# A change to a kernel

A Trainium2 kernel in Tile. Each change is traced through the code before it is run; then its result is given, and at the end why.

## The inputs

From the reference program:

~~~python
D_MODEL = 1024
BATCH = 1
SEQ = 512
DEPTH = 2
N_MIXERS = 2
N_HEADS = 16
HEAD_DIM = D_MODEL // N_HEADS
Q_BLOCK = 128
CONV_WIDTH = 3
D_FF = 4 * D_MODEL
PLE_DIM = 256
N_ATTN = (DEPTH + 1) // 2
N_CONV = DEPTH // 2
RMS_EPS = 1e-6
NEG_INF = -1e30
kernel_name = "fox_shortconv_hybrid_trunk"
_drawn_inputs = setup_inputs
def setup_inputs(seed: int = 0) -> dict:
    key = jax.random.key(seed)
    ks = jax.random.split(key, 14)
    f32 = jnp.float32
    nrm = lambda k, shape, scale: jax.random.normal(k, shape, f32) * scale
    x = jax.random.normal(ks[0], (BATCH, SEQ, D_MODEL), f32)
    p = jax.random.normal(ks[1], (DEPTH, BATCH, SEQ, PLE_DIM), f32)
    norm_g = 1.0 + nrm(ks[2], (DEPTH, 6, D_MODEL), 0.05)
    w_attn_in = nrm(ks[3], (N_ATTN, D_MODEL, 3 * D_MODEL + N_HEADS), D_MODEL ** -0.5)
    b_forget = 2.0 + nrm(ks[4], (N_ATTN, N_HEADS), 0.5)
    w_attn_out = nrm(ks[5], (N_ATTN, D_MODEL, D_MODEL), D_MODEL ** -0.5)
    w_conv_in = nrm(ks[6], (N_CONV, D_MODEL, 3 * D_MODEL), D_MODEL ** -0.5)
    conv_w = nrm(ks[7], (N_CONV, CONV_WIDTH, D_MODEL), CONV_WIDTH ** -0.5)
    w_conv_out = nrm(ks[8], (N_CONV, D_MODEL, D_MODEL), D_MODEL ** -0.5)
    w_mlp_up = nrm(ks[9], (DEPTH, D_MODEL, D_FF), D_MODEL ** -0.5)
    w_mlp_down = nrm(ks[10], (DEPTH, D_FF, D_MODEL), D_FF ** -0.5)
    w_ple_proj = nrm(ks[11], (DEPTH, PLE_DIM, D_MODEL), PLE_DIM ** -0.5)
    w_ple_gate = nrm(ks[12], (DEPTH, D_MODEL, D_MODEL), D_MODEL ** -0.5)
    return {"x": x, "p": p, "norm_g": norm_g, "w_attn_in": w_attn_in,
            "b_forget": b_forget, "w_attn_out": w_attn_out, "w_conv_in": w_conv_in,
            "conv_w": conv_w, "w_conv_out": w_conv_out, "w_mlp_up": w_mlp_up,
            "w_mlp_down": w_mlp_down, "w_ple_proj": w_ple_proj, "w_ple_gate": w_ple_gate}
def setup_inputs(seed=0):
    import zlib
    import numpy as np
    out = dict(_drawn_inputs(seed))
    spreads = {}
    factors = {}
    for name, (base, spread) in spreads.items():
        noise = np.random.default_rng([zlib.crc32(name.encode()), seed]).standard_normal(out[name].shape)
        drawn = base * np.exp(spread * noise) if base else spread * noise
        out[name] = __import__('jax').numpy.asarray(drawn.astype(out[name].dtype))
    for name, factor in factors.items():
        out[name] = (out[name] * factor).astype(out[name].dtype)
    return out
~~~

## The kernel

This version passes the check below. Parts that the changes do not touch are left out, as marked.

~~~python
from contextlib import ExitStack
import concourse.bass as bass
import concourse.tile as tile
from concourse import mybir
from concourse._compat import with_exitstack
from concourse.masks import make_identity
F32 = mybir.dt.float32
F32R = mybir.dt.float32r
AF = mybir.ActivationFunctionType
ALU = mybir.AluOpType
PSUM = bass.MemoryType.PSUM
DRAM = bass.MemoryType.DRAM
P = 128
D = 1024
S = 512
H = 16
HD = 64
FF = 4096
KT = D // P
NB = S // P
EPS = 1e-6
NEG = -1e30
PUT_OFF = 46000
LAG = 2
AHEAD = 2
PAGES = 70
RAWS = 14
LEAD = 1
V_CHUNKS = ((0, 512), (768, 272), (512, 256))
SOON = 8
O_SOON = 1
FEW = 4
BLOCKS = ((0, 0), (1, 0), (0, 1), (1, 1), (2, 1), (3, 1), (2, 0), (3, 0))
EARLY = 4
TURNED = 2
BY_HAND = 2
LEFT = 10
LATE = 0
PRODUCTS = {
    1: ("A11", "B11"), 2: ("A12", "B21"), 3: ("S4", "B22"), 4: ("A22", "T4"),
    5: ("S1", "T1"), 6: ("S2", "T2"), 7: ("S3", "T3"),
}
STEPS = (1, 2, 4, 5, 6, 7, 3)
SEVENS = "cb"
QUARTERS = ("A11", "A12", "S2", "S1", "S3", "S4", "A22")
ON_POOL = ('S3', 'S4')
class Pair:
    def __init__(self, hi, lo):
        self.hi, self.lo = hi, lo
    def at(self, view):
        return Pair(view(self.hi), view(self.lo))
@with_exitstack
def trunk(ctx: ExitStack, tc, x, pT, g, gT, wv, wqk, bf, wo, wci, wcq, cw, wco, wup, wdn, wpp, wpg, out):
    nc = tc.nc
    pool = lambda name, bufs, **k: ctx.enter_context(tc.tile_pool(name=name, bufs=bufs, **k))
# ... lines 56 to 62 left out
    def page(name, dtype=F32):
        return pages.tile([P, S], dtype, tag="pg", name=name)
    def bank(name):
        return psum.tile([P, S], F32, tag="ps", name=name)
    def stat(name, n=1, dtype=F32):
        return small.tile([P, n], dtype, tag=f"st{n}", name=name, bufs=32 if n == 1 else 8)
    ident = consts.tile([P, P], F32, tag="ident", name="ident")
    make_identity(nc, ident)
    junk = consts.tile([P, S], F32, tag="junk", name="junk")
    neg_half = consts.tile([P, 1], F32, tag="neg_half", name="neg_half")
    nc.gpsimd.memset(neg_half, -0.5)
    loads, order, where, ready, fetched, begun = [], [], {}, {}, [], [0]
    derived, recipes = {}, {}
    last_norm = []
    def plan(key, src):
        where[key] = len(order)
        order.append((key, len(loads)))
        loads.append(src)
    def plan_sums(key, forms, quarters, sums):
        at = {}
        for name, src in quarters:
            at[name] = len(loads)
            loads.append(src)
        for name in forms:
            where[(*key, *name)] = len(order)
            order.append(((*key, *name), at.get(name, key)))
        recipes[key] = at, sums
    def plan_down(l, gr):
        plan_sums(
# ... lines 92 to 94 left out
                ((name, p), wdn[l, c, 4 * gr + 2 * p + r])
                for name, r, c in (("B11", 0, 0), ("B21", 1, 0), ("B12", 0, 1), ("B22", 1, 1))
                for p in range(2)
            ],
            [
                ((name, p), (a, p), (b, p), ALU.subtract)
                for p in range(2)
                for name, a, b in (("T1", "B12", "B11"), ("T3", "B22", "B12"),
                                   ("T2", "B22", "T1"), ("T4", "B21", "T2"))
            ],
        )
    def plan_sevens(key, srcs):
        plan_sums(
            key,
            [(f,) for f in QUARTERS],
            [((name,), src) for name, src in zip(("A11", "A12", "A21", "A22"), srcs)],
            [
                ((name,), (a,), (b,), op)
                for name, a, b, op in (
                    ("S1", "A21", "A22", ALU.add), ("S2", "S1", "A11", ALU.subtract),
                    ("S3", "A11", "A21", ALU.subtract), ("S4", "A12", "S2", ALU.subtract),
                )
            ],
        )
    def fetch(upto):
        while len(fetched) < min(upto, len(loads)):
            n = len(fetched)
            raw = raws.tile([P, S], F32, tag="raw", name=f"raw{n}")
            fetched.append(raw)
            src = loads[n]
            nc.sync.dma_start(raw[:, : src.shape[-1]], src)
    def derive(key):
        at, sums = recipes.pop(key)
        fetch(max(at.values()) + 1)
        B = {name: fetched[n][:, :S] for name, n in at.items()}
        for name, a, b, op in sums:
            t = page("_".join(str(u) for u in (*key, *name)))
            derived[(*key, *name)] = t
            B[name] = t[:, :S]
            ins = nc.gpsimd.tensor_tensor(out=B[name], in0=B[a], in1=B[b], op=op)
            if last_norm:
                tc.add_manual_dep(
                    ins.ins, last_norm.pop().ins.name,
                    mybir.DependencyInfo(mybir.DependencyClass.Sync, mybir.DependencyReason.DATA),
                )
    def prepare(upto, lows=None):
        while begun[0] < min(upto, len(order)):
            n = begun[0]
            begun[0] += 1
            key, at = order[n]
            for of in (key[:3], key[:2]):
                if of in recipes:
                    derive(of)
            hi, lo = page(f"wh{n}", F32R), page(f"wl{n}", F32R)
            if isinstance(at, tuple):
                raw, w = derived.pop(key), S
                eng = nc.gpsimd if (key[0] == "dn" and key[2] > 0) or key[-1] in ON_POOL else nc.vector
            else:
                fetch(at + 1)
                raw, eng, w = fetched[at], lows or nc.vector, loads[at].shape[-1]
                fetched[at] = None
            split(hi[:, :w], lo[:, :w], raw[:, :w], eng)
            ready[key] = Pair(hi[:, :w], lo[:, :w])
    def wide(*key, soon=SOON):
        prepare(where[key] + 1 + soon)
        return ready[key]
    def narrow(*key, k, c, soon=SOON):
        c += k % 2 * 256
        return wide(*key, k // 2, soon=soon).at(lambda u: u[:, c : c + P])
    for l in range(2):
        if l == 0:
            for c, (_, width) in enumerate(V_CHUNKS):
                for k in range(KT * width // 512 if width < 272 else KT):
                    plan(("v", c, k), wv[c][k])
            for i in range(KT):
                for j in range(4):
                    plan(("qk", i, j), wqk[i, j])
            for k in range(KT):
                for n in range(2):
                    plan(("o", n, k), wo[n, k])
        else:
            for s, key in enumerate((("cu", 0), ("b", 0), ("cu", 1))):
                for j in range(4):
                    plan((*key, j), wci[s, j])
            for i in range(2, KT, 2):
                for name in "ucb":
                    s = "cub".index(name)
                    if name in SEVENS:
                        plan_sevens((name, i), [wcq[i // 2 - 1, s, j] for j in range(4)])
                    else:
                        for j in range(4):
                            plan((name, i, j), wcq[i // 2 - 1, s, j])
            for n in range(2):
                for k in range(KT):
                    plan(("co", n, k), wco[n, k])
        for gr in range(8):
            for i in range(2):
                for j in range(4):
                    plan(("up", l, 2 * gr + i, j), wup[l, 2 * gr + i, j])
            if gr < 7:
                plan_down(l, gr)
                continue
            for n in range(2):
                for f in range(4):
                    plan(("dn", l, gr, n, f), wdn[l, n, 4 * gr + f])
        for k in range(2):
            plan(("p", l, k), pT[l, :, k, :])
# ... lines 202 to 208 left out
    def put_off(key, work, columns=PUT_OFF):
        later.append((streamed[0] + columns, key, work))
    def due():
        while later and later[0][0] <= streamed[0]:
            later.pop(0)[2]()
    def need(*keys):
        while any(k in keys for _, k, _ in later):
            later.pop(0)[2]()
    def mm3(ps, a, b, start, stop):
        nc.tensor.matmul(ps, a.hi, b.hi, start=start, stop=False)
        nc.tensor.matmul(ps, a.lo, b.hi, start=False, stop=False)
        nc.tensor.matmul(ps, a.hi, b.lo, start=False, stop=stop)
        streamed[0] += 3 * ps.shape[-1]
        due()
    def split(hi, lo, src, eng=nc.vector):
        nc.scalar.copy(hi, src)
        return eng.tensor_tensor(out=lo, in0=src, in1=hi.bitcast(F32), op=ALU.subtract)
    def gain(l, i):
        ts = [page(f"g{l}_{i}_{n}") for n in range(2)]
        for n in range(2):
            nc.sync.dma_start(
                ts[n][:, :S],
                g[6 * l + i : 6 * l + i + 1, n * S : (n + 1) * S].partition_broadcast(P),
            )
        return ts
    def rstd(parts, name):
        v, y = stat(f"{name}_v"), stat(f"{name}_y")
        nc.gpsimd.tensor_scalar(
            out=v, in0=parts[0], scalar1=parts[1], scalar2=EPS, op0=ALU.add, op1=ALU.add
        )
        nc.gpsimd.tensor_tensor(out=y, in0=v, in1=neg_half, op=ALU.pow)
        return y
    def squares(src, name):
        ss = stat(name)
        nc.scalar.activation(junk, src, AF.Square, scale=D**-0.5, accum_out=ss)
        return ss
    def products(src, name):
        ss = stat(name)
        nc.vector.tensor_tensor_reduce(
            out=page(f"{name}_sq")[:, :S], in0=src, in1=src, scale=1.0 / D, scalar=EPS,
            op0=ALU.mult, op1=ALU.add, accum_out=ss,
        )
        return ss
    def stats(t, xs, name):
        return rstd([squares(xs[n][:, :S], f"{name}_q{n}_{t}") for n in range(2)], f"{name}_r{t}")
    def scaled(t, n, xs, r, gB, name):
        h = page(f"{name}_h{t}_{n}")
        last_norm[:] = [nc.vector.scalar_tensor_tensor(
            out=h[:, :S], in0=xs[n][:, :S], scalar=r, in1=gB[n][:, :S],
            op0=ALU.mult, op1=ALU.mult,
        )]
        return h
    def turned(t, n, h, name):
        ps = bank(f"{name}_p{t}_{n}")
        for j in range(4):
            nc.tensor.transpose(ps[:, j * P : (j + 1) * P], h[:, j * P : (j + 1) * P], ident)
        return ps
    def keep(t, n, ps, hT):
        to = lambda h: h[:, 4 * n : 4 * n + 4, t * P : (t + 1) * P]
        split(to(hT.hi), to(hT.lo), ps.rearrange("p (j c) -> p j c", j=4))
    def pre_norm(t, xs, gB, hT, name, also=lambda t, n, ps: None):
        r = stats(t, xs, name)
        hs = [scaled(t, n, xs, r, gB, name) for n in range(2)]
        def turn():
            for n in range(2):
                ps = turned(t, n, hs[n], name)
                keep(t, n, ps, hT)
                also(t, n, ps)
        put_off(t, turn)
    turned_x = Pair(
        *(normed.tile([P, KT, S], F32R, tag=f"hT{s}", name=f"hT{s}") for s in "hl")
    )
    def gained(m, gB, n, name, out=None):
        mg = page(name) if out is None else out
        nc.vector.tensor_tensor(out=mg[:, :S], in0=m, in1=gB[n][:, :S], op=ALU.mult)
        return mg
    def residual(t, mg, sums, xs, name):
        r = rstd(sums, f"{name}_r{t}")
        for n in range(2):
            nc.vector.scalar_tensor_tensor(
                out=xs[n][:, :S], in0=mg[n][:, :S], scalar=r, in1=xs[n][:, :S],
                op0=ALU.mult, op1=ALU.add,
            )
    def load_x(name, t):
        xs = [page(f"{name}{t}_{n}") for n in range(2)]
        for n in range(2):
            eng = nc.scalar if name == "xa" and n else nc.sync
            eng.dma_start(xs[n][:, :S], x[t * P : (t + 1) * P, n * S : (n + 1) * S])
        return xs
    def tokens_of(pair, t):
        return pair.at(lambda h: h[:, t * P : (t + 1) * P])
    def tokens(pair, k, t):
        return pair.at(lambda h: h[:, k, t * P : (t + 1) * P])
    def soon(t, n):
        return FEW if n else SOON
    def mixer_out(kind, lhs, xs, gB, then, opened):
        mgs, sums = {}, {}
        for t, n in BLOCKS:
            if (t, n) == (2, 0):
                prepare(where[kind, 1, KT - 1] + 1 + SOON)
            at = (t, n) in opened
            ps = opened.pop((t, n)) if at else bank(f"{kind}{n}_{t}")
            for k in range(KT - 1 if at else 0, KT):
                mm3(ps, lhs(k, t), wide(kind, n, k, soon=soon(t, n)), k == 0, k == KT - 1)
            sums[t, n] = squares(ps, f"{kind}s{n}_{t}")
            mgs[t, n] = gained(ps, gB, n, f"{kind}m{n}_{t}")
            if (t, 1 - n) in mgs:
                residual(t, *([d.pop((t, i)) for i in range(2)] for d in (mgs, sums)), xs[t],
                         f"{kind}r")
                then(t)
    def attention(hT, first_x, g_col, by_hand):
        vs = [[page(f"v{t}_{i}", F32R) for i in range(4)] for t in range(NB)]
        n_f = NB * H
        logit = stat("logit", n_f)
        lf = Pair(stat("lf_h", n_f, F32R), stat("lf_l", n_f, F32R))
        neg_c = dram.tile([NB, H, S], F32, tag="neg_c", name="neg_c")
        def logs():
            e, u, lg = stat("f_e", n_f), stat("f_u", n_f), stat("f_l", n_f)
            neg = stat("f_n", n_f)
            nc.vector.tensor_scalar(out=neg, in0=logit, scalar1=-1.0, scalar2=None, op0=ALU.mult)
            nc.vector.tensor_tensor(out=neg, in0=logit, in1=neg, op=ALU.min)
            nc.scalar.activation(e, neg, AF.Exp)
            nc.vector.tensor_scalar(out=u, in0=e, scalar1=1.0, scalar2=None, op0=ALU.add)
            nc.scalar.activation(lg, u, AF.Ln)
            rest, ru = stat("f_r", n_f), stat("f_ru", n_f)
            nc.vector.scalar_tensor_tensor(
                out=rest, in0=u, scalar=-1.0, in1=e, op0=ALU.add, op1=ALU.subtract
            )
            nc.vector.reciprocal(ru, u)
            nc.vector.tensor_tensor(out=rest, in0=rest, in1=ru, op=ALU.mult)
            nc.vector.tensor_tensor(out=lg, in0=lg, in1=rest, op=ALU.subtract)
            logf = stat("logf", n_f)
            nc.vector.scalar_tensor_tensor(
                out=logf, in0=logit, scalar=0.0, in1=lg, op0=ALU.min, op1=ALU.subtract
            )
            split(lf.hi, lf.lo, logf)
        def sums_of_logs(tri):
            ps_c = bank("ps_c")
            for b in range(NB):
                for half in (lf.hi, lf.lo):
                    nc.tensor.matmul(
                        ps_c[:H, b * P :], half[:, b * H : (b + 1) * H], tri[:, : S - b * P],
                        start=b == 0 and half is lf.hi, stop=b == NB - 1 and half is lf.lo,
                    )
            c_T = page("c_T")
            nc.vector.tensor_copy(c_T[:H, :S], ps_c[:H, :])
            for b in range(NB):
                n = (b + 1) * P
                t = page(f"neg_c{b}")
                nc.vector.tensor_scalar(
                    out=t[:H, :n], in0=c_T[:H, :n], scalar1=c_T[:H, b * P : b * P + 1],
                    scalar2=-1.0, op0=ALU.subtract, op1=ALU.mult,
                )
                nc.sync.dma_start(neg_c[b, :, :n], t[:H, :n])
        def values(c, t, ps=None):
            c0, width = V_CHUNKS[c]
            n_v = min(width, D - c0)
            done = ps is not None
            ps = ps if done else bank(f"v{c}_{t}")
            for k in () if done else range(KT):
                if width == 256:
                    w = wide("v", c, k // 2).at(lambda u: u[:, k % 2 * 256 : k % 2 * 256 + 256])
                else:
                    w = wide("v", c, k)
                mm3(ps[:, :width], tokens(hT, k, t), w, k == 0, k == KT - 1)
            def keep_v():
                if n_v < width:
                    nc.vector.tensor_tensor(
                        out=logit[:, t * H : (t + 1) * H], in0=ps[:, n_v:width], in1=b_f,
                        op=ALU.add,
                    )
                for c1 in range(0, n_v, 256):
                    src = ps[:, c1 : c1 + 256].rearrange("p (i e d) -> p i e d", e=2, d=HD)
                    block = vs[t][(c0 + c1) // 256].rearrange("p (i r) -> p i r", i=2)
                    for e in range(2):
                        hi = block[:, :, 192 * e : 192 * e + HD]
                        lo = block[:, :, 64 + 64 * e : 128 + 64 * e]
                        split(hi, lo, src[:, :, e, :])
            return keep_v
        stacked, probs, outs, both = {}, {}, {}, {}
        def project(i):
            heads = [[page(f"{n}{i}_{e}", F32R) for n in ("qs", "kh", "kl")] for e in range(2)]
            stacked[i] = heads
            for s in (1, 0):
# ... lines 393 to 400 left out
                for e in range(2):
                    a, b = slice(64 * e, 64 * e + 64), slice(64 - 64 * e, 128 - 64 * e)
                    q, kh, kl = heads[e]
                    if s == 0:
                        nc.scalar.mul(q[a, :S], ps[a, :], HD**-0.5)
                        nc.vector.scalar_tensor_tensor(
                            out=q[b, :S], in0=ps[a, :], scalar=HD**-0.5,
                            in1=q[a, :S].bitcast(F32), op0=ALU.mult, op1=ALU.subtract,
                        )
                    else:
                        split(kh[a, :S], kl[a, :S], ps[a, :])
                        for h in (kh, kl):
                            nc.sync.dma_start(h[b, :S].bitcast(F32), h[a, :S].bitcast(F32))
                yield
        def bias(h):
# ... lines 416 to 422 left out
            for b, pr in enumerate(probs[h]):
                n = (b + 1) * P
                nc.sync.dma_start(pr, neg_c[b, h : h + 1, :n].partition_broadcast(P))
                nc.gpsimd.affine_select(
                    out=pr[:, b * P : n], in_=pr[:, b * P : n], compare_op=ALU.is_ge,
                    fill=NEG, base=0, pattern=[[-1, P]], channel_multiplier=1,
                )
        def scores(h, b):
# ... lines 431 to 434 left out
            qb = q[:, b * P : n]
            nc.tensor.matmul(ps[:, :n], qb, kh[:, :n], start=True, stop=False)
            nc.tensor.matmul(ps[:, :n], qb, kl[:, :n], start=False, stop=True)
            nmx, sm, rs = (stat(f"{s}{h}_{b}") for s in ("nmx", "sm", "rs"))
            nc.vector.tensor_tensor_reduce(
                out=pr, in0=ps[:, :n], in1=pr, scale=-1.0, scalar=3e38, op0=ALU.add,
# ... lines 441 to 443 left out
            nc.vector.reciprocal(rs, sm)
            nc.gpsimd.tensor_scalar(out=pr, in0=pr, scalar1=rs, scalar2=None, op0=ALU.mult)
        weights, mixed = {}, {}
        def turn(h, j):
            ps = bank(f"pT{h}_{j}")
            for b in range(j, NB):
                nc.tensor.transpose(
                    ps[:, b * P : (b + 1) * P], probs[h][b][:, j * P : (j + 1) * P], ident
                )
            ph, pl = page(f"ph{h}_{j}", F32R), page(f"pl{h}_{j}", F32R)
            split(ph[:, j * P : S], pl[:, j * P : S], ps[:, j * P :])
            weights[h, j] = (ph, pl)
        def mix(h, j):
# ... lines 457 to 463 left out
            v = vs[j][h // 4][:, h % 4 * P : (h % 4 + 1) * P]
            ph, pl = weights.pop((h, j))
            nc.tensor.matmul(ps_o[:, q0:], v, ph[:, q0:S], start=j == 0, stop=False)
            nc.tensor.matmul(ps_o[:, q0:], v, pl[:, q0:S], start=False, stop=j == NB - 1)
            if j == NB - 1:
                a, b = slice(64 * e, 64 * e + 64), slice(64 - 64 * e, 128 - 64 * e)
                o2 = page(f"o2{h}")
                nc.scalar.copy(o2[a, :S], ps_o[b, :])
                nc.vector.tensor_tensor(
                    out=outs[h // 2][a, :S], in0=ps_o[a, :], in1=o2[a, :S], op=ALU.add
                )
                if e == 1:
                    complete.append(h // 2)
                    split_o()
        banks_o = {}
        oT, complete, streaming = [], [], [True]
        def split_o():
            if streaming:
                return
            if not oT:
                oT.append(turned_x)
            while complete:
                k = complete.pop(0)
                split(oT[0].hi[:, k, :], oT[0].lo[:, k, :], outs.pop(k)[:, :S])
        def out_part(ts, ks):
            streaming.clear()
            split_o()
            for k in ks:
                for t in ts:
                    for n in range(2):
                        if (t, n) not in banks_o:
                            banks_o[t, n] = bank(f"o{n}_{t}")
                        w = wide("o", n, k, soon=O_SOON)
                        mm3(banks_o[t, n], tokens(oT[0], k, t), w, k == 0, False)
                        yield
        def stream():
            for i in range(1, KT):
                yield from project(i)
            yield from out_part((0,), range(6))
            yield from out_part((1,), range(6))
            prepare(where["o", 1, KT - 1] + 1)
            yield from out_part((0, 1), (6,))
        name, E = "n0", mybir.EngineType
        turns, banks_v = {}, [bank(f"v0_{t}") for t in range(2)]
        def mean_squares(t):
            half = lambda n: first_x[t][n][:, :S]
            return squares(half(0), f"{name}_q0_{t}"), products(half(1), f"{name}_q1_{t}")
        def scale_rows(t, q):
            r = stat(f"{name}_r{t}")
            v = stat(f"{name}_v{t}")
            nc.vector.tensor_tensor(out=v, in0=q[0], in1=q[1], op=ALU.add)
            nc.gpsimd.tensor_tensor(out=r, in0=v, in1=neg_half, op=ALU.pow)
            hs = []
            for n in range(2):
                hs.append(page(f"{name}_h{t}_{n}"))
                nc.vector.tensor_scalar(
                    out=hs[n][:, :S], in0=first_x[t][n][:, :S], scalar1=r, scalar2=None,
                    op0=ALU.mult,
                )
            return hs
        def turn_rows(t, hs):
            for n in range(2):
                turns[t, n] = turned(t, n, hs[n], name)
        def keep_rows(t, n):
            ps = turns.pop((t, n))
            for j in range(4):
                k = 4 * n + j
                src, h = ps[:, j * P : (j + 1) * P], tokens(hT, k, t)
                nc.scalar.mul(h.hi, src, g_col[:, k : k + 1])
                nc.vector.scalar_tensor_tensor(
                    out=h.lo, in0=src, scalar=g_col[:, k : k + 1], in1=h.hi.bitcast(F32),
                    op0=ALU.mult, op1=ALU.subtract,
                )
        def part(t, k, p, of, start=False, stop=False):
            nc.tensor.matmul(
                banks_v[t], getattr(tokens(hT, k, t), p), getattr(ready["v", 0, k], of),
                start=start, stop=stop,
            )
        def parts(t, ks, stop=False):
            for p, of in (("hi", "hi"), ("lo", "hi"), ("hi", "lo")):
                for k in ks:
                    part(t, k, p, of, start=k == 0 and p == of, stop=stop and k == ks[-1] and of == "lo")
        with tc.manual_schedule(engines={E.PE, E.DVE, E.Activation, E.Pool}):
            work(12)
            q = mean_squares(0)
            hs = scale_rows(0, q)
            prepare(3, nc.gpsimd)
            turn_rows(0, hs)
            keep_rows(0, 0)
            prepare(4, nc.gpsimd)
            q = mean_squares(1)
            for k in range(3):
                part(0, k, "hi", "hi", start=k == 0)
            for k in range(3):
                part(0, k, "lo", "hi")
            part(0, 3, "hi", "hi")
            part(0, 3, "lo", "hi")
            for k in range(3):
                part(0, k, "hi", "lo")
            hs = scale_rows(1, q)
            turn_rows(1, hs)
            part(0, 3, "hi", "lo")
            keep_rows(1, 0)
            keep_rows(0, 1)
            prepare(KT - 1, nc.gpsimd)
            prepare(KT)
            parts(1, range(4))
            q = mean_squares(2)
            hs = scale_rows(2, q)
            keep_rows(1, 1)
            parts(0, range(4, KT), True)
            turn_rows(2, hs)
            q = mean_squares(3)
            hs = scale_rows(3, q)
            for n in range(2):
                keep_rows(2, n)
            values(0, 0, banks_v[0])()
            parts(1, range(4, KT), True)
            turn_rows(3, hs)
            prepare(KT + 2, nc.gpsimd)
            for n in range(2):
                keep_rows(3, n)
            values(0, 1, banks_v[1])()
            for t in (2, 3):
                prepare(KT + 3 * t - 2, nc.gpsimd)
                values(0, t)()
        tri = page("tri", F32R)
        ones = page("ones")
        nc.gpsimd.memset(ones[:, :S], 1.0)
        nc.gpsimd.affine_select(
            out=ones[:, :S], in_=ones[:, :S], compare_op=ALU.is_ge, fill=0.0, base=0,
            pattern=[[1, S]], channel_multiplier=-1,
        )
        nc.vector.tensor_copy(tri[:, :S], ones[:, :S])
        for t in range(NB):
            values(1, t)()
        logs()
        for t in range(NB):
            values(2, t)()
            if t == 2:
                sums_of_logs(tri)
        bias(0)
        bias(1)
        for _ in project(0):
            pass
        main = stream()
        for _ in range(8):
            next(main)
        n_sc, done = 4 * H, 8
        for c in range(-8, n_sc + LAG):
            if c == n_sc - BY_HAND:
                by_hand.enter_context(tc.manual_schedule(engines={E.PE}))
            share = 2 * (c + 9) if c < n_sc - 16 else 112 + (c - n_sc + 17) * (28 - LEFT) // (15 + LAG)
            while done < share + AHEAD:
                next(main, None)
                done += 1
            if 0 <= c < n_sc:
                turn(c // 4, c % 4)
            if c >= LAG:
                mix((c - LAG) // 4, (c - LAG) % 4)
            if c + 8 < n_sc:
                scores((c + 8) // 4, c % 4)
            if c % 4 == 0 and 1 < (c + 8) // 4 + LEAD < H:
                bias((c + 8) // 4 + LEAD)
        for _ in main:
            pass
        return oT[0], banks_o
    def conv(hT, full):
        taps = consts.tile([P, KT, 3], F32, tag="taps", name="taps")
        nc.sync.dma_start(taps, cw)
        ys = []
        def project(key, s, name, lo, hi):
            need(*range(lo // P, hi // P))
            ps = bank(name)
            for k in range(KT):
                mm3(
                    ps[:, : hi - lo], narrow(*key, k=k, c=s * P),
                    hT.at(lambda h: h[:, k, lo:hi]), k == 0, k == KT - 1,
                )
            return ps
        T = {}
        def sums_of_tokens():
            for name, a, b in (("T1", "B12", "B11"), ("T2", "B22", "T1"),
                               ("T3", "B22", "B12"), ("T4", "B21", "T2")):
                for q in range(2):
                    full[name, q] = page(f"{name}f{q}")
                    t = full[name, q][:, :S]
                    nc.vector.tensor_tensor(
                        out=t, in0=full[a, q][:, :S], in1=full[b, q][:, :S], op=ALU.subtract
                    )
                    T[name, q] = Pair(page(f"{name}h{q}", F32R), page(f"{name}l{q}", F32R))
                    split(T[name, q].hi[:, :S], T[name, q].lo[:, :S], t)
        def second(name, k):
            if name[0] == "T":
                return T[name, k // 2].at(lambda u: u[:, k % 2 * 256 : k % 2 * 256 + 256])
            k, t = k + 4 * (name[1] == "2"), 256 * (name[2] == "2")
            return hT.at(lambda u: u[:, k, t : t + 256])
        def sevens(key, name):
            out = [page(f"{name}{e}") for e in range(2)]
            L, R = slice(0, 256), slice(256, S)
            def products(*pairs):
                ps = bank(f"{name}_{pairs[0][0]}")
                for (a, b), c in zip(pairs, (L, R)):
                    for k in range(4):
                        w = wide(*key, a).at(lambda u: u[:, k * P : (k + 1) * P])
                        mm3(ps[:, c], w, second(b, k), k == 0, k == 3)
                return ps
# ... lines 671 to 673 left out
            u2, u34 = u[:, L], page(f"{name}v")
            nc.scalar.copy(u2, ps[:, L])
            add(out[0][:, L], ps[:, R], u2)
            p65 = products(("S2", "T2"), ("S1", "T1"))
# ... lines 678 to 686 left out
        def taps_of(i, z, y, b, lo, hi):
            n = hi - lo
            a = page(f"za{i}_{lo}")
            nc.scalar.mul(a[:, :n], z[:, lo:hi], taps[:, i, 2:3])
            for w in (1, 0):
                c = max(2 - w - lo, 0)
                nc.vector.scalar_tensor_tensor(
                    out=a[:, c:n], in0=z[:, lo + c + w - 2 : hi + w - 2],
                    scalar=taps[:, i, w : w + 1], in1=a[:, c:n], op0=ALU.mult, op1=ALU.add,
                )
            nc.vector.tensor_tensor(out=a[:, :n], in0=b[:, :n], in1=a[:, :n], op=ALU.mult)
            split(y.hi[:, lo:hi], y.lo[:, lo:hi], a[:, :n])
        def times(out, x, y):
            nc.vector.tensor_tensor(out=out, in0=x, in1=y, op=ALU.mult)
        for i0 in range(0, KT, 2):
            zs = [page(f"z{i}") for i in (i0, i0 + 1)]
            both = [Pair(page(f"yh{i}", F32R), page(f"yl{i}", F32R)) for i in (i0, i0 + 1)]
            if i0 == 0:
                for lo, hi in ((0, 256), (256, 512)):
                    n = hi - lo
                    for e in range(2):
                        c = project(("cu", e), 0, f"c{e}_{lo}", lo, hi)
                        u = project(("cu", e), 1, f"u{e}_{lo}", lo, hi)
                        cs = page(f"cs{e}_{lo}")
                        nc.scalar.copy(cs[:, :n], c[:, :n])
                        times(zs[e][:, lo:hi], u[:, :n], cs[:, :n])
                        if e:
# ... lines 714 to 717 left out
                        taps_of(e, zs[e], both[e], b, lo, hi)
            else:
                got = {}
                for name in "ucb":
                    if name in SEVENS:
                        got[name] = [o[:, :S] for o in sevens((name, i0), f"{name}{i0}")]
                    else:
                        got[name] = [
                            project((name, i0), e, f"{name}{i0 + e}", 0, S) for e in range(2)
                        ]
                    if name == "u" and name not in SEVENS:
                        us = [page(f"us{i0 + e}")[:, :S] for e in range(2)]
                        for e in range(2):
                            nc.scalar.copy(us[e], got["u"][e])
                        got["u"] = us
                    if name == "c":
# ... lines 734 to 739 left out
    def mlp(l, hT, xs, then, late):
        acc, lows = {}, {}
        def square(out, r):
            nc.scalar.activation(out, r, AF.Square)
        def up(gr, done, soon=lambda f: SOON):
            for lo, hi in ((0, 256), (256, 512)) if gr == 0 else ((0, 512),):
                n = hi - lo
                for f in range(4):
                    need(*range(lo // P, hi // P), *(range(NB) if f == 3 else ()))
                    ps = bank(f"up{l}_{gr}_{f}_{lo}")
                    for k in range(KT):
# ... lines 751 to 755 left out
                    nc.scalar.activation(r[:, :n], ps[:, :n], AF.Relu)
                    done(f, lo, hi, r)
        def halves(gr, f, names, src, A):
            w = S // 2 * len(names)
            part = Pair(*(page(f"{names[0]}{s}{l}_{gr}_{f}", F32R) for s in "hl"))
            lows[gr] = split(part.hi[:, :w], part.lo[:, :w], src[:, :w])
            for name, c in zip(names, (slice(0, S // 2), slice(S // 2, S))):
                A[name, f // 2] = part.at(lambda h: h[:, c])
        def quarters(gr, f, q, s, A):
            L, R = slice(0, S // 2), slice(S // 2, S)
            sums = lambda out, a, b, op: nc.gpsimd.tensor_tensor(out=out, in0=a, in1=b, op=op)
            if f % 2 == 0:
                s[f] = page(f"s34{l}_{gr}_{f}")
                sums(s[f][:, L], q[f][:, L], q[f][:, R], ALU.subtract)
                return
            left, right = q[f - 1], q[f]
            halves(gr, f, ("A12", "A22"), right, A)
            s12, s34 = page(f"s12{l}_{gr}_{f}"), s[f - 1]
            sums(s12[:, L], left[:, R], right[:, R], ALU.add)
            sums(s12[:, R], s12[:, L], left[:, L], ALU.subtract)
            sums(s34[:, R], right[:, L], s12[:, R], ALU.subtract)
            halves(gr, f, ("S1", "S2"), s12, A)
            halves(gr, f, ("S3", "S4"), s34, A)
        def down(gr, A):
            for i in STEPS:
# ... lines 781 to 789 left out
                for s in range(2):
                    if gr == 0:
                        acc[i, s] = page(f"acc{l}_{i}_{s}")
                        nc.scalar.copy(acc[i, s][:, :S], banks[s])
                    else:
                        a = acc[i, s][:, :S]
                        ins = nc.vector.tensor_tensor(out=a, in0=banks[s], in1=a, op=ALU.add)
                        if gr == 1:
                            tc.add_manual_dep(
                                ins.ins, lows[gr].ins.name,
                                mybir.DependencyInfo(
                                    mybir.DependencyClass.NoSync, mybir.DependencyReason.DATA
                                ),
                            )
        def combine():
            for s in range(2):
                for to, i in ((2, 1), (6, 1), (7, 6), (4, 7), (6, 5), (3, 6), (5, 7)):
                    a = acc[to, s][:, :S]
                    nc.gpsimd.tensor_tensor(out=a, in0=a, in1=acc[i, s][:, :S], op=ALU.add)
            return {
                (2 * half + s, n): acc[i, s]
                for s in range(2) for i, half, n in ((2, 0, 0), (3, 0, 1), (4, 1, 0), (5, 1, 1))
            }
        for gr in range(7):
            A, s, q = {}, {}, {f: page(f"q{l}_{gr}_{f}") for f in range(4)}
            def done(f, lo, hi, r):
                square(q[f][:, lo:hi], r[:, : hi - lo])
                if lo == 0 and f % 2 == 0:
                    halves(gr, f, ("A11",), q[f], A)
                if hi == S:
                    quarters(gr, f, q, s, A)
            up(gr, done)
            down(gr, A)
        total, hs, gB = combine(), [], []
        def done(f, lo, hi, r):
            h = Pair(*(page(f"h{s}{l}_{f}", F32R) for s in "hl"))
            nc.scalar.activation(h.hi[:, :S], r[:, :S], AF.Square)
            sq = page(f"q{l}_{f}")
            square(sq[:, :S], r[:, :S])
            nc.vector.tensor_tensor(
                out=h.lo[:, :S], in0=sq[:, :S], in1=h.hi[:, :S].bitcast(F32), op=ALU.subtract
            )
            hs.append(h)
            if f == LATE:
                gB.extend(late())
        up(7, done, lambda f: SOON + 2 * f)
        for t in range(NB):
            banks = [bank(f"dn{l}_7_{t}_{n}") for n in range(2)]
            for f, n in [(f, n) for f in range(4) for n in range(2)] if t == 0 else [
                (f, n) for n in range(2) for f in range(4)
            ]:
                w = wide("dn", l, 7, n, f, soon=14)
                mm3(banks[n], tokens_of(hs[f], t), w, f == 0, f == 3)
            for n in range(2):
                a = total[t, n][:, :S]
                nc.vector.tensor_tensor(out=a, in0=banks[n], in1=a, op=ALU.add)
            fs = [total[t, n][:, :S] for n in range(2)]
            sums = [squares(f, f"fs{l}_{t}_{n}") for n, f in enumerate(fs)]
            mg = [gained(f, gB, n, None, total[t, n]) for n, f in enumerate(fs)]
            residual(t, mg, sums, xs[t], f"mr{l}")
            then(t)
    def ple(l, hT, xs, gB, then):
        def proj(t, n):
            pe = bank(f"pp{l}_{n}_{t}")
            for k in range(2):
                mm3(
                    pe, tokens_of(wide("p", l, k), t),
                    wide("pp", l, n, k), k == 0, k == 1,
                )
            return pe
        early = []
        for i, (t, n) in enumerate(BLOCKS[:EARLY]):
            if i == TURNED:
                need(BLOCKS[0][0])
            early.append(proj(t, n))
        mgs, sums = {}, {}
        for t, n in BLOCKS:
            need(t)
            if (t, n) == (2, 0):
                prepare(where["pg", l, 1, KT - 1] + 1 + SOON)
            pe = early.pop(0) if early else None
            if pe is None and l == 1 and (t, n) == BLOCKS[-1]:
                pe = proj(t, n)
            ps = bank(f"pg{l}_{n}_{t}")
# ... lines 874 to 877 left out
            nc.scalar.activation(gate[:, :S], ps, AF.Sigmoid)
            pe = pe or proj(t, n)
            e = page(f"e{l}_{n}_{t}")
            nc.vector.tensor_tensor(out=e[:, :S], in0=pe, in1=gate[:, :S], op=ALU.mult)
            sums[t, n] = squares(e[:, :S], f"es{l}_{n}_{t}")
            mgs[t, n] = gained(e[:, :S], gB, n, f"em{l}_{n}_{t}")
            if (t, 1 - n) in mgs:
                residual(t, *([d.pop((t, i)) for i in range(2)] for d in (mgs, sums)), xs[t],
                         f"er{l}")
                then(t)
    warm = page("warm", F32R)
    nc.vector.memset(warm[:, :S].bitcast(F32), 1.0)
    g_col = consts.tile([P, KT], F32, tag="g_col", name="g_col")
    with tc.manual_schedule(engines={mybir.EngineType.SP, mybir.EngineType.Activation}):
        first_x = [load_x("xa", 0)]
        nc.sync.dma_start(g_col, gT)
        fetch(4)
        first_x.append(load_x("xc", 1))
        fetch(KT)
        first_x += [load_x("xc", t) for t in (2, 3)]
        b_f = consts.tile([P, H], F32, tag="bf", name="b_f")
        nc.sync.dma_start(b_f, bf[0:1, :].partition_broadcast(P))
    def work(n):
        ps = bank("warm_p")
        for _ in range(n):
            nc.tensor.matmul(ps, warm[:, :P], warm[:, :S], start=True, stop=True)
    kept = dram.tile([2, NB, 2, P, S], F32, tag="kept", name="kept")
    hT = turned_x
# ... lines 906 to 911 left out
    for l in range(2):
# ... lines 913 to 926 left out
        def late():
            for t in range(NB):
                for n in range(2):
                    xs[t][n] = page(f"xd{l}_{t}_{n}")
                    nc.sync.dma_start(xs[t][n][:, :S], kept[l, t, n])
            g3 = gain(l, 3)
            g4.extend(gain(l, 4))
            return g3
# ... lines 935 to 937 left out
        if l == 0:
# ... lines 939 to 941 left out
            def quarters(t, n, ps):
                for q in range(2):
                    at = f"B{n + 1}{t // 2 + 1}", q
                    if t % 2 == 0:
                        full[at] = page(f"{at[0]}f{q}")
                    to = full[at][:, :S].rearrange("p (k c) -> p k c", k=2)
                    nc.scalar.copy(
                        to[:, :, t % 2 * P : (t % 2 + 1) * P],
                        ps[:, q * 256 : q * 256 + 256].rearrange("p (k c) -> p k c", k=2),
                    )
            then = lambda t: pre_norm(t, xs[t], g0, hT, "n0b", quarters)
        else:
            def then(t):
                for n in range(2):
                    nc.sync.dma_start(
                        out[t * P : (t + 1) * P, n * S : (n + 1) * S], xs[t][n][:, :S]
                    )
        ple(l, h4, xs, g5, then)
def layout(x, p, norm_g, w_attn_in, b_forget, w_attn_out, w_conv_in, conv_w, w_conv_out,
           w_mlp_up, w_mlp_down, w_ple_proj, w_ple_gate):
    import numpy as np
    def tiles(w, k, c):
        K, C = w.shape
        t = w.reshape(K // (P * k), k, P, C // c, c).transpose(3, 0, 2, 1, 4)
        return t.reshape(C // c, K // (P * k), P, k * c)
# ... lines 967 to 970 left out
    for c, (c0, w) in enumerate(V_CHUNKS):
        got[f"wv{c}"] = tiles(wa[:, 2 * D + c0 : 2 * D + c0 + w], 2 if w == 256 else 1, w)[0]
    qk = np.concatenate(
        [wa[:, :D].reshape(D, KT, P), wa[:, D : 2 * D].reshape(D, KT, P)], axis=2
# ... lines 975 to 995 left out
def kernel(**inputs):
# ... lines 997 to 1000 left out
    aps = {
        n: nc.dram_tensor(f"in_{n}", a.shape, mybir.dt.from_np(a.dtype), kind="ExternalInput").ap()
# ... lines 1003 to 1005 left out
    out = nc.dram_tensor("out_0", (S, D), F32, kind="ExternalOutput").ap()
# ... lines 1007 to 1011 left out
~~~

## The check

Each version is built for the chip and then run in the instruction-level simulator with its race detector on. The run must end, and the outputs must be finite and agree with the reference within bounds. A version can fail by a data race, a semaphore race, a deadlock, NaN or inf, wrong values, a read of memory that it has not written, or a refusal by the build. The simulator fills memory that was never written with NaN and refuses most reads of bytes that still belong to an earlier tile. Tile gives a tile its slot at its first write; tiles of one tag take their slots in the order in which the code first writes them, while other ready work may be reordered; a deadlock over slots is found when the kernel is built. The race detector takes semaphore waits and drains, with what follows from them, as order. Queue order serves between TensorE's matmuls and transposes, except in the row-tile case below; on another engine it does not order a compute instruction's write after an earlier compute instruction's read, whatever the distance. It also counts as data races, when nothing orders them, two engines on one PSUM bank and 32-partition quadrant, reads included; two matmuls from different row tiles of one tiling mode into one bank and quadrant; and two Pool instructions in which different Q7 cores both read or both write the same 16 partitions, the cores being counted from each operand's start partition. A wait on an engine's compute instruction covers its earlier compute instructions. Most reads of SBUF or PSUM bytes last written under another tensor's name are refused, padding included.

## Change 1, to the kernel above

~~~diff
--- before.py
+++ after.py
@@ -1,4 +1,5 @@
 from contextlib import ExitStack
+from functools import partial
 import concourse.bass as bass
 import concourse.tile as tile
 from concourse import mybir
@@ -137,7 +138,9 @@
                     ins.ins, last_norm.pop().ins.name,
                     mybir.DependencyInfo(mybir.DependencyClass.Sync, mybir.DependencyReason.DATA),
                 )
-    def prepare(upto, lows=None):
+    def low_part(lo, src, hi, eng):
+        return eng.tensor_tensor(out=lo, in0=src, in1=hi.bitcast(F32), op=ALU.subtract)
+    def prepare(upto, held=None):
         while begun[0] < min(upto, len(order)):
             n = begun[0]
             begun[0] += 1
@@ -151,9 +154,13 @@
                 eng = nc.gpsimd if (key[0] == "dn" and key[2] > 0) or key[-1] in ON_POOL else nc.vector
             else:
                 fetch(at + 1)
-                raw, eng, w = fetched[at], lows or nc.vector, loads[at].shape[-1]
+                raw, eng, w = fetched[at], nc.vector, loads[at].shape[-1]
                 fetched[at] = None
-            split(hi[:, :w], lo[:, :w], raw[:, :w], eng)
+            if held is None:
+                split(hi[:, :w], lo[:, :w], raw[:, :w], eng)
+            else:
+                nc.scalar.copy(hi[:, :w], raw[:, :w])
+                held.append(partial(low_part, lo[:, :w], raw[:, :w], hi[:, :w]))
             ready[key] = Pair(hi[:, :w], lo[:, :w])
     def wide(*key, soon=SOON):
         prepare(where[key] + 1 + soon)
@@ -508,11 +515,12 @@
         def mean_squares(t):
             half = lambda n: first_x[t][n][:, :S]
             return squares(half(0), f"{name}_q0_{t}"), products(half(1), f"{name}_q1_{t}")
-        def scale_rows(t, q):
-            r = stat(f"{name}_r{t}")
-            v = stat(f"{name}_v{t}")
+        def inverse(t, q):
+            v, r = stat(f"{name}_v{t}"), stat(f"{name}_r{t}")
             nc.vector.tensor_tensor(out=v, in0=q[0], in1=q[1], op=ALU.add)
             nc.gpsimd.tensor_tensor(out=r, in0=v, in1=neg_half, op=ALU.pow)
+            return r
+        def scale_rows(t, r):
             hs = []
             for n in range(2):
                 hs.append(page(f"{name}_h{t}_{n}"))
@@ -539,54 +547,64 @@
                 banks_v[t], getattr(tokens(hT, k, t), p), getattr(ready["v", 0, k], of),
                 start=start, stop=stop,
             )
-        def parts(t, ks, stop=False):
-            for p, of in (("hi", "hi"), ("lo", "hi"), ("hi", "lo")):
+        def parts(t, ks, order, stop=False):
+            for p, of in order:
                 for k in ks:
-                    part(t, k, p, of, start=k == 0 and p == of, stop=stop and k == ks[-1] and of == "lo")
+                    part(t, k, p, of, k == 0 and p == of, stop and k == ks[-1] and of == "lo")
+        HH, LH, HL = ("hi", "hi"), ("lo", "hi"), ("hi", "lo")
+        held = []
+        def low(eng):
+            held.pop(0)(eng)
         with tc.manual_schedule(engines={E.PE, E.DVE, E.Activation, E.Pool}):
             work(12)
-            q = mean_squares(0)
-            hs = scale_rows(0, q)
-            prepare(3, nc.gpsimd)
+            r = inverse(0, mean_squares(0))
+            hs = scale_rows(0, r)
+            prepare(3, held)
+            low(nc.gpsimd)
+            low(nc.gpsimd)
             turn_rows(0, hs)
             keep_rows(0, 0)
-            prepare(4, nc.gpsimd)
-            q = mean_squares(1)
-            for k in range(3):
-                part(0, k, "hi", "hi", start=k == 0)
-            for k in range(3):
-                part(0, k, "lo", "hi")
-            part(0, 3, "hi", "hi")
-            part(0, 3, "lo", "hi")
-            for k in range(3):
-                part(0, k, "hi", "lo")
-            hs = scale_rows(1, q)
+            prepare(4, held)
+            r = inverse(1, mean_squares(1))
+            parts(0, range(3), (HH, LH))
+            parts(0, range(3, 4), (HH, LH))
+            parts(0, range(2), (HL,))
+            last = held.pop()
+            last(nc.vector)
+            hs = scale_rows(1, r)
+            low(nc.gpsimd)
             turn_rows(1, hs)
-            part(0, 3, "hi", "lo")
             keep_rows(1, 0)
             keep_rows(0, 1)
-            prepare(KT - 1, nc.gpsimd)
-            prepare(KT)
-            parts(1, range(4))
-            q = mean_squares(2)
-            hs = scale_rows(2, q)
+            prepare(KT, held)
+            parts(1, range(4), (HH, LH))
+            parts(0, range(2, 4), (HL,))
+            parts(1, range(4), (HL,))
+            low(nc.gpsimd)
+            low(nc.gpsimd)
+            r = inverse(2, mean_squares(2))
+            hs = scale_rows(2, r)
+            low(nc.gpsimd)
             keep_rows(1, 1)
-            parts(0, range(4, KT), True)
+            low(nc.vector)
+            parts(0, range(4, KT), (HH, LH, HL), True)
             turn_rows(2, hs)
-            q = mean_squares(3)
-            hs = scale_rows(3, q)
+            r = inverse(3, mean_squares(3))
+            hs = scale_rows(3, r)
             for n in range(2):
                 keep_rows(2, n)
             values(0, 0, banks_v[0])()
-            parts(1, range(4, KT), True)
+            parts(1, range(4, KT), (HH, LH, HL), True)
             turn_rows(3, hs)
-            prepare(KT + 2, nc.gpsimd)
             for n in range(2):
                 keep_rows(3, n)
             values(0, 1, banks_v[1])()
             for t in (2, 3):
-                prepare(KT + 3 * t - 2, nc.gpsimd)
-                values(0, t)()
+                done = values(0, t)
+                prepare(KT + 4 * t - 4, held)
+                while held:
+                    low(nc.gpsimd if len(held) % 2 else nc.vector)
+                done()
         tri = page("tri", F32R)
         ones = page("ones")
         nc.gpsimd.memset(ones[:, :S], 1.0)
~~~

### Trace

1. The hunks in order.
- The import adds `partial`.
- `prepare(upto, lows=None)` becomes `prepare(upto, held=None)`. A helper `low_part` is added. With a list given, only the ScalarE copy into `hi` is issued, and a callable that writes `lo` is appended. Tags touched are `pg` (hi, lo) and `raw`.
- `scale_rows` is divided into `inverse` (stats `v`, `r`, tag `st1`) and `scale_rows(t, r)`.
- `parts` takes an `order` argument. New names are `HH`, `LH`, `HL`, `held` and `low`.
- The manual block is reordered: lows are placed by hand on Pool or VectorE, the HL products of token blocks 0 and 1 move, and the `prepare` calls with `nc.gpsimd` disappear. PSUM banks `v0_0`, `v0_1` and the turn banks are touched.

2. Does every deferred `lo` get written before it is read? The list is run by hand.
- `prepare(3, held)` gives [0,1,2]. Two `low(nc.gpsimd)` write lo0 and lo1, leaving [2].
- `prepare(4, held)` gives [2,3]. `last = held.pop()` takes 3 and `last(nc.vector)` writes lo3, leaving [2].
- The next `low(nc.gpsimd)` pops index 0, so it writes lo2, leaving [].
- `prepare(KT, held)` gives [4,5,6,7]. Three Pool lows write lo4, lo5, lo6, and `low(nc.vector)` writes lo7, leaving [].

No `pop` meets an empty list.

3. Now the readers of `lo`, which are only the HL products.
- `parts(0, range(2), (HL,))` reads lo0 and lo1, both written before it.
- `parts(0, range(2, 4), (HL,))` and `parts(1, range(4), (HL,))` stand after the writes of lo3 and lo2.
- `parts(0, range(4, KT), (HH, LH, HL), True)` stands after `low(nc.vector)` for lo7.
- `parts(1, range(4, KT), ...)` is later still.

So each read follows its write in trace order, under the same tile, and Tile draws the wait from that access history.

4. Are the hT operands written in time? For t=0, k 0..3, `keep_rows(0, 0)` precedes the first `parts`. For t=1, k 0..3, `keep_rows(1, 0)` precedes `parts(1, range(4), (HH, LH))`. For t=0, k 4..7, `keep_rows(0, 1)` precedes. For t=1, k 4..7, `keep_rows(1, 1)` precedes the last group. Each `keep_rows` pops a bank that `turn_rows` has filled: (0,*) after `turn_rows(0, hs)`, (1,*) after `turn_rows(1, hs)`. The `hs` passed at each turn is the one from the immediately preceding `scale_rows`.

5. Accumulation in `v0_0`: HH 0..2, LH 0..2, HH3, LH3, HL 0..1, HL 2..3, then HH, LH, HL over 4..7. That is 24 matmuls, each pair once. Start is `k == 0 and p == of`: true only for HH with k=0, the first matmul into that bank. In the call with `range(3, 4)` it is false. Stop needs `of == "lo"`, k=7 and `stop=True`, so it marks the final HL7.

For `v0_1`: HH and LH over 0..3, HL over 0..3, then twelve over 4..7, again 24. Its start falls on HH0 only. Could the interleaving of two open groups clear bits? The Trainium skill's PSUM page states that `first_mm` clears the 2 KiB bank it writes; the two groups have separate `bank` tiles of [128, 512] fp32, one full bank each. The sums agree with the old ones.

6. The tail: `done = values(0, t)` now precedes `prepare(KT + 4 * t - 4, held)`. For t=2, `values(0, 2)` calls `wide("v", 0, k)`, which runs `prepare(k + 9)` with `held=None`. With `begun` at 8, the trips are k=0 → 9, k=3 → 12, k=7 → 16: entries 8..15 are split in full, `lo` on VectorE, width 272. Then `prepare(12, held)` does nothing, and `while held` sees [].

For t=3, `prepare(16, held)` is again idle, as is the inner `prepare`, at most 16. The intended Pool/VectorE alternation never happens, but nothing is left unwritten: each of those entries goes through `split`. A missed optimisation, not an error.

7. Could `held` entries have been stranded by `wide` reading `ready`? `values(0, 2)` takes `ready["v", 0, k]` for k 0..7; lo0..lo7 were written by step 2. `partial` binds the slices at the time of `prepare`, so a later `hi` or `raw` does not replace them in the closure.

8. Deadlock over slots: `raw` has 14. Raws 0..7 are used by the eight lows, and raws 8..13 fill the remaining six slots. Raws 14 and 15 need the slots of raws 0 and 1, whose last readers are the first two Pool lows, long before. `fetched[at] = None` drops the list reference only; the read by the low is still recorded, so release waits for it.

For `pg`, listing generously at `values(0, 3)`: first_x 8, weights 16 + 16, vs 8, warm 1, plus a few `h` and `sq` pages, around 55 to 60 against 70. The old version prepared to 16 at the same place. The lo pages are first written later than their hi pages, and slots go by first write, so the unwritten ones hold nothing.

9. PSUM banks are first written in the order warm, turn0 ×2, v0_0, turn1 ×2, v0_1, turn2 ×2. Seven precede turn2. The pool's size is in an unprinted line; an eight-bank pool would need warm and the first turn0 bank, released by `work` and `keep_rows(0, 0)`, both earlier. That first-write order is unchanged by the diff.

10. Cycles between engines under the manual order: could VectorE wait for something behind it? `last(nc.vector)` needs hi3, a ScalarE copy issued in `prepare(4, held)`, which needs only raw3 and an earlier queue. `low(nc.vector)` for lo7 needs hi7, from `prepare(KT, held)`. On Pool, lo2 comes after the `pow` for t=1; that `pow` needs `v`, added on VectorE before `last`. Lows 4 and 5 precede the `pow` for t=2 and need only ScalarE copies. Every edge points backwards in the traced order, so no ring closes.

11. Operand rules: `low_part` is the same subtraction `split` issues, SBUF to SBUF, so Pool meets no PSUM. All operands start at partition 0, so each Q7 core keeps its own sixteen partitions and VectorE's two inputs share a quadrant. `inverse` issues the same add and `pow` on `st1` stats (32 slots, few live), read by `scale_rows` afterwards.

12. Names: `order` in `parts` shadows the outer list only inside that function. Printed callers of `prepare` outside the block pass one argument; `project`, `scores`, `bias`, `mix` and other partly omitted bodies could not be checked for a second one. `lows` inside `mlp` is its own dictionary.

13. Weighing: no fault was found. The riskiest access is the HL read of lo2 and lo3, taken out of list order by `held.pop()`; it is closed by `last(nc.vector)` and the following `low(nc.gpsimd)`, both ahead of `parts(0, range(2, 4), (HL,))`. The forecast is that the version passes; what remains is scheduling or slot pressure in unprinted lines.

Verdict before the run: it passes the check (chance of passing: 90 in 100).

### Result

The version passed the check. It also gave the right result on a Trainium2 chip.

## Why change 1 passed

A near version read memory that it had not written, or went out of bounds:

~~~text
RuntimeError: Attempt to read data for sbuf tensor wl7_270 (id: 78) accessed memory that's uninitialized
~~~

From that version to this one:

~~~diff
--- before.py
+++ after.py
@@ -587,6 +587,6 @@
             low(nc.gpsimd)
             keep_rows(1, 1)
+            low(nc.vector)
             parts(0, range(4, KT), (HH, LH, HL), True)
-            low(nc.vector)
             turn_rows(2, hs)
             r = inverse(3, mean_squares(3))
~~~

The change takes `lo` out of `split`. With a list given, `prepare` issues only `nc.scalar.copy(hi[:, :w], raw[:, :w])` and appends a callable for `lo`, while `ready[key]` already offers both halves. A later `low` must therefore issue each write before an HL matmul that reads it.

`prepare(KT, held)` leaves entries 4 to 7 in `held`. Three `low(nc.gpsimd)` calls write 4, 5 and 6, and `low(nc.vector)` writes 7. Their first readers are the HL products of `parts(0, range(4, KT), (HH, LH, HL), True)`, whose last matmul reads `lo` of k = 7. In this version `low(nc.vector)` stands just before that call, so the read has a traced producer and Tile can draw the wait.

The near version traced the same `low(nc.vector)` after the call. Its message names `wl7_270`, which fits `page(f"wl{n}", F32R)` for n = 7. The refused read is likely the HL matmul of token block 0 at k = 7; the message does not name the reader.

The rule comes from the code and the message: Tile draws a read's dependency on a write only if that write is traced earlier, so a callable not yet called protects nothing. In the kernel before the change, `split` wrote `hi` and `lo` inside `prepare`, so no such gap could open.

The trace in hindsight. Steps 2 and 3 decided it: they ran `held` by hand and put the write of lo7 before its first reader, exactly the order the near version broke.

Step 9 is false in "would need warm and the first turn0 bank". Seven banks precede the two of turn 2, making nine, so an eight-bank pool needs only one released, and warm suffices. The conclusion is unaffected.

Step 13 named lo2 and lo3 as riskiest; the near run shows that lo7 was equally exposed, though step 3 had closed it.

The pool sizes in steps 8 and 9 and the unseen callers in step 12 rested on left-out lines; the pass settles those doubts for this version.

To carry over. When a change makes a write deferred, through a list of callables, replay the list pop by pop and check that each call is traced before the first instruction that reads its tile, the last entry included.
